# A change to a kernel

A Trainium2 kernel in raw Bass. Each change is traced through the code before it is run; then its result is given, and at the end why.

## The inputs

From the reference program:

~~~python
D_MODEL = 1024
BATCH = 1
SEQ = 1024
DEPTH = 1
CHUNK = 64
WINDOW = 128
WIN_CHUNKS = WINDOW // CHUNK
KEY_BLOCK = WIN_CHUNKS * CHUNK
HEAD_DIM = 64
ATTN_WIDTH = D_MODEL // 2
N_Q_HEADS = ATTN_WIDTH // HEAD_DIM
N_KV_HEADS = 2
Q_PER_KV = N_Q_HEADS // N_KV_HEADS
KV_WIDTH = N_KV_HEADS * HEAD_DIM
POOL_WIDTH = D_MODEL - ATTN_WIDTH
POOL_WINDOWS = (2, 4, 8, 16)
N_POOL_GROUPS = len(POOL_WINDOWS)
POOL_GROUP_DIM = POOL_WIDTH // N_POOL_GROUPS
IN_WIDTH = ATTN_WIDTH + 2 * KV_WIDTH + POOL_WIDTH
MIX_WIDTH = ATTN_WIDTH + POOL_WIDTH
D_FF = -(-8 * D_MODEL // (3 * 256)) * 256
N_BUCKETS = 32
MAX_DISTANCE = 128
EPS = 1e-6
NEG_INF = -1e30
N_MOD = 6
kernel_name = "hybrid_swa_sink_pool_block"
_drawn_inputs = setup_inputs
def setup_inputs(seed: int = 0) -> dict:
    key = jax.random.key(seed)
    ks = jax.random.split(key, 20)
    f32 = jnp.float32
    nrm = lambda k, shape, s: jax.random.normal(k, shape, f32) * s
    return {
        "x": nrm(ks[0], (BATCH, SEQ, D_MODEL), 1.0),
        "c": nrm(ks[1], (BATCH, D_MODEL), 1.0),
        "w_ada": nrm(ks[2], (DEPTH, D_MODEL, N_MOD * D_MODEL), 0.5 * D_MODEL ** -0.5),
        "b_ada": nrm(ks[3], (DEPTH, N_MOD * D_MODEL), 0.1),
        "norm1_gain": 1.0 + nrm(ks[4], (DEPTH, D_MODEL), 0.05),
        "w_in": nrm(ks[5], (DEPTH, D_MODEL, IN_WIDTH), D_MODEL ** -0.5),
        "q_gain": 1.0 + nrm(ks[6], (DEPTH, HEAD_DIM), 0.05),
        "k_gain": 1.0 + nrm(ks[7], (DEPTH, HEAD_DIM), 0.05),
        "attn_sinks": nrm(ks[8], (DEPTH, N_Q_HEADS), 0.5),
        "rel_bias_table": nrm(ks[9], (N_BUCKETS, N_Q_HEADS), 0.5),
        "w_pool": nrm(ks[10], (DEPTH, N_POOL_GROUPS, POOL_GROUP_DIM, POOL_GROUP_DIM), POOL_GROUP_DIM ** -0.5),
        "pool_scale": 1.0 + nrm(ks[11], (DEPTH, POOL_WIDTH), 0.1),
        "attn_out_gain": 1.0 + nrm(ks[12], (DEPTH, ATTN_WIDTH), 0.05),
        "pool_out_gain": 1.0 + nrm(ks[13], (DEPTH, POOL_WIDTH), 0.05),
        "w_out": nrm(ks[14], (DEPTH, MIX_WIDTH, D_MODEL), MIX_WIDTH ** -0.5),
        "norm2_gain": 1.0 + nrm(ks[15], (DEPTH, D_MODEL), 0.05),
        "w_gate": nrm(ks[16], (DEPTH, D_MODEL, D_FF), D_MODEL ** -0.5),
        "w_up": nrm(ks[17], (DEPTH, D_MODEL, D_FF), D_MODEL ** -0.5),
        "w_down": nrm(ks[18], (DEPTH, D_FF, D_MODEL), D_FF ** -0.5),
    }
def setup_inputs(seed=0):
    import zlib
    import numpy as np
    out = dict(_drawn_inputs(seed))
    spreads = {}
    factors = {'norm1_gain': 4.099,
     'q_gain': 8.0,
     'k_gain': 8.0,
     'attn_sinks': 8.0,
     'attn_out_gain': 5.202,
     'pool_out_gain': 5.202,
     'norm2_gain': 4.005}
    for name, (base, spread) in spreads.items():
        noise = np.random.default_rng([zlib.crc32(name.encode()), seed]).standard_normal(out[name].shape)
        drawn = base * np.exp(spread * noise) if base else spread * noise
        out[name] = __import__('jax').numpy.asarray(drawn.astype(out[name].dtype))
    for name, factor in factors.items():
        out[name] = (out[name] * factor).astype(out[name].dtype)
    return out
~~~

## The kernel

This version passes the check below. Parts that the changes do not touch are left out, as marked.

~~~python
import math
from contextlib import ExitStack
import numpy as np
import concourse.bass as bass
from concourse import mybir
ALU = mybir.AluOpType
ACT = mybir.ActivationFunctionType
AX = mybir.AxisListType
F32 = mybir.dt.float32
F32R = mybir.dt.float32r
P = 128
EPS = 1e-6
# ... lines 13 to 16 left out
NKV = 2
# ... lines 18 to 35 left out
def build_program(nc, x, c, w_ada, b_ada, norm1_gain, w_in, q_gain, k_gain, attn_sinks, rel_bias_table,
                  w_pool, pool_scale, attn_out_gain, pool_out_gain, w_out, norm2_gain, w_gate, w_up,
                  w_down, identity, onehot, inv_count, out):
    SEQ, D = x.shape[1], x.shape[2]
    NT = SEQ // P
    KT = D // P
# ... lines 42 to 50 left out
    HALF = 512
# ... lines 52 to 60 left out
    with ExitStack() as ctx:
# ... lines 62 to 67 left out
        vcol = sb("vcol", [P, 96])
        mod_col = sb("mod_col", [P, 4, KT])
        g1bc = sb("g1bc", [P, D])
        g2bc = sb("g2bc", [P, D])
# ... lines 72 to 93 left out
        KB = 1024
        BASE = nc.sbuf_base
# ... lines 96 to 98 left out
        GU = XIN + 32 * KB
# ... lines 100 to 110 left out
        (qkv, p_sb, sq_qk, ss_qk, ms_qk, rs_qk, qn, kn, kT, bias, pext, win_a, win_b, mix_p, wpl, qbd, v_nat,
         v_mix, s_sb, pt_sb, nmax, nmax0, sinkin, sinkex, rowsum, den, rden, sinks, nsinks, mT, sq_m, sq_s,
         acc) = row_of(
# ... lines 114 to 123 left out
            ("acc", [P, 2, D]))
# ... lines 125 to 131 left out
        m_raw = place("m_raw", [P, KT, SEQ], BASE + 32 * KB)
        h_lo = place("h_lo", [P, KT, SEQ], BASE + 32 * KB, F32R)
        wo_hi = place("wo_hi", [P, KT, D], BASE + 64 * KB, F32R)
        wo_raw = place("wo_raw", [P, KT, D], RAW)
        wo_lo = place("wo_lo", [P, KT, D], RAW, F32R)
# ... lines 137 to 143 stand in the diff
        ring = [[place(f"ring{m}{b}", [P, 2, KT // 2, P], (GU + (40 + 4 * m) * KB, BASE + (64 + 4 * m) * KB)[b], F32R)
                 for b in range(2)] for m in range(2)]
        s1 = [place(f"s1_{m}", [P, KT // 2, P], BASE + (72 + 2 * m) * KB) for m in range(2)]
        s2 = [place(f"s2_{m}", [P, KT // 2, P], BASE + (76 + 2 * m) * KB) for m in range(2)]
        s3 = [place(f"s3_{m}", [P, KT // 2, P], BASE + (96 + 2 * m) * KB) for m in range(2)]
        bs = place("bs", [P, KT // 2, 2, HALF], BASE + 80 * KB, F32R)
        bs2 = [place(f"bs2_{h}", [P, KT // 2, HALF], BASE + (104 + 16 * h) * KB, F32R) for h in range(2)]
        p1s = [place(f"p1s_{m}", [P, HALF], BASE + (100 + 2 * m) * KB) for m in range(2)]
        u2s = [place(f"u2s_{m}", [P, HALF], BASE + (112 + 2 * m) * KB) for m in range(2)]
        u3s = [place(f"u3s_{m}", [P, HALF], BASE + (116 + 2 * m) * KB) for m in range(2)]
        silu_sb = g1bc[:, HALF:]
        act_hi = place("act_hi", [P, 2, SEQ], GU, F32R)
        act_lo = place("act_lo", [P, 2, SEQ], GU + 8 * KB, F32R)
        wd_hi = place("wd_hi", [P, 2, D], BASE + 104 * KB, F32R)
        wd_lo = place("wd_lo", [P, 2, D], GU + 16 * KB, F32R)
        raw_d = place("raw_d", [P, 2, D], BASE + 120 * KB)
        ps = ctx.enter_context(nc.psum_tensor("ps", [P, 8, HALF], F32))
        def bank(b):
            return ps[:, b, :]
# ... lines 163 to 167 left out
        QG = BA + 6 * KT
        KG = QG + 1
        NV = KG + 1
        SCALE1, SHIFT1, GATE1, SHIFT2, SCALE2, GATE2 = 1, 0, 2, 3, 4, 5
        BG = (GATE1, SCALE2, SHIFT2)
        ADA = (SCALE1, SHIFT1, *BG, GATE2)
# ... lines 174 to 177 left out
        SUMMED = {2: GATE1, 4: SCALE2, 6: SHIFT2}
        assert sum(FOLDS) == len(BG) * KT
        HALF0 = (0, 1, 3, 5)
        HALF1 = (2, 4, 6, 7)
        TILES = HALF0 + HALF1
        PARTNER = dict(zip(HALF1, HALF0))
# ... lines 184 to 190 stand in the diff
        assert len(STG_ORDER) == 8
        def tok(t):
            u = TILES.index(t)
            return slice(u * P, (u + 1) * P)
        NPROD = 7
        A11, A12, S2, S3, A22, S1, S4 = range(NPROD)
        GA, GB, GC = (0, 1), (2, 3), (4, 5)
# ... lines 198 to 200 left out
        gate_in = sem("gate_in")
# ... lines 202 to 250 left out
        qT_done, kT_done, pT_done = sem("qT_done"), sem("kT_done"), sem("pT_done")
        qT_evac, kT_evac, pT_evac = sem("qT_evac"), sem("kT_evac"), sem("pT_evac")
# ... lines 253 to 268 left out
        mhi_done, mlo_done = sem("mhi_done"), sem("mlo_done")
        oa_chain, op_chain = sem("oa_chain"), sem("op_chain")
# ... lines 271 to 274 left out
        t_rows, t_sum, t_hi, t_lo = sem("t_rows"), sem("t_sum"), sem("t_hi"), sem("t_lo")
        stg_out = [sem(f"stg_out{b}") for b in range(2)]
        t_back, t_out = sem("t_back"), sem("t_out")
        bs_in, bs_used = sem("bs_in"), sem("bs_used")
        a_sum, a_hi, a_lo = sem("a_sum"), sem("a_hi"), sem("a_lo")
        prod_done, p1_copied, taken = sem("prod_done"), sem("p1_copied"), sem("taken")
# ... lines 281 to 295 left out
        def a_block(m, o):
            f, k = {A11: (0, 0), A12: (0, 1), A22: (1, 1)}[o]
# ... lines 298 to 300 left out
        def a_source(m, o):
            return {S1: s1, S2: s2, S3: s3, S4: s2}[o][m][:, :, :] if o in (S1, S2, S3, S4) else a_block(m, o)
        SUMS = ((S1, 0), (S3, 0), (S1, 1), (S3, 1), (S2, 0), (S2, 1), (S4, 0), (S4, 1))
        def summed(p, o, m):
            return 8 * p + SUMS.index((o, m)) + 1
        def prod(p, o, m):
            return 2 * NPROD * p + 2 * o + m + 1
# ... lines 308 to 316 stand in the diff
                return stg[STG_ORDER.index((t, w)) % 2][:, low]
            cols = slice(HALF1.index(t) * P, (HALF1.index(t) + 1) * P)
            if w == T3:
                return bs[:, :, low, cols]
            if w == T4:
                return bs2[low][:, :, cols]
            k = slice(0, KT // 2) if w == T1 else slice(KT // 2, KT)
# ... lines 324 to 326 left out
        def _(sp):
            sp.dma_start(ident[:, :], identity).then_inc(c_in, 16)
            sp.dma_start(vrow[0:KT, :], c[0].rearrange("(r p) -> r p", p=P)).then_inc(c_in, 16)
            for v, mm in enumerate((SCALE1, SHIFT1)):
                for k in range(KT):
# ... lines 332 to 337 stand in the diff
                    sp.wait_ge(ada_used, n - RING + 1)
                sp.dma_start(piece_view(n), wa_d[k * P:(k + 1) * P, mm * D:(mm + 1) * D]).then_inc(stage_in[n % RING], 16)
                if (mm, k) == (GATE1, KT - 1):
                    for j in range(KT // 2):
# ... lines 342 to 345 left out
            def load_raw(p, m, first=False):
                if not first:
                    sp.wait_ge(a_sum, summed(p - 1, S4, m))
                sp.dma_start(raw_w[m][:, :, :], (wg_d, wu_d)[m][:, bass.ds(p * 2 * P, 2 * P)].rearrange(
                    "(k p) n -> p k n", p=P)).then_inc(raw_in[m], 16)
            def load_stream(p, n, first=False):
                for k in range(KT // 2):
                    if k < KT // 2 - 1:
                        sp.wait_ge(bs_used, (KT // 2 - 1) * (3 * p + n - 2) + k + 1)
                    elif first:
                        sp.wait_ge(prod_done, prod(0, S3, 1))
                    else:
                        sp.wait_ge(prod_done, (prod(p, S4, 1) - 2 * NPROD, prod(p, S3, 1), prod(p, A22, 1))[n])
                    sp.dma_start(bs[:, k].bitcast(F32), bs_dram[n][:, k]).then_inc(bs_in, 16)
# ... lines 360 to 399 left out
            store_stage(2, T3)
            store_stage(2, T4)
            store_stage(2, B22)
            sp.wait_ge(g2_acc_done, 1)
            load_raw(0, 0, first=True)
            load_raw(0, 1, first=True)
            store_stage(4, T3)
            store_stage(4, T4)
            store_stage(4, B22)
# ... lines 409 to 411 left out
            sp.dma_start(bs[:, :, :, 0:2 * P].bitcast(F32), bs_dram[0][:, :, :, 0:2 * P]).then_inc(t_back, 16)
            for h in range(2):
                sp.dma_start(bs2[h][:, :, 0:2 * P].bitcast(F32), bs_dram[1][:, :, h, 0:2 * P]).then_inc(t_back, 16)
            store_direct(6, T3)
# ... lines 416 to 429 stand in the diff
                load_stream(p, 0)
                load_down(p)
                if not last:
                    load_raw(p + 1, 0)
                    load_raw(p + 1, 1)
# ... lines 435 to 444 left out
        def _(act):
# ... lines 446 to 452 left out
            act.activation(cact[:, 0, :], bank(3)[:, 0:KT], ACT.Exp, scale=-1.0).then_inc(cexp_done, 1)
# ... lines 454 to 465 left out
            def norm_x(t):
# ... lines 467 to 469 left out
                xt = xn[:, t % 2, :]
                act.activation(xt, x_st[:, t % 2, :], ACT.Square, accum_out=ssx[:, t:t + 1]).then_inc(ssx_done, 1)
                act.wait_ge(rsx_done, t + 1)
                act.activation(xt, x_st[:, t % 2, :], ACT.Copy, scale=rsx[:, t:t + 1]).then_inc(xn_done, 1)
                if t + 2 < NT:
                    load_x(t + 2)
            def h_high(t):
# ... lines 477 to 479 left out
                act.activation(ht_hi[:, t % 2].rearrange("p k t -> p (k t)"), xn[:, t % 2, :], ACT.Copy).then_inc(hhi_done, 1)
            def wi_high(j):
                act.wait_ge(piece_in[j], 16)
                act.activation(wi_hi[:, j, :], wi_raw[:, j, :], ACT.Copy).then_inc(wi_hi_done, 1)
            def h_rows_act(t, k0, k1):
                act.wait_ge(xT_done, t + 1)
                for k in range(k0, k1):
                    last = act.activation(xn[:, t % 2, k * P:(k + 1) * P], x_transposed(t, k), ACT.Identity,
                                          scale=a1[:, k:k + 1], bias=mod_col[:, 1, k:k + 1])
# ... lines 489 to 514 left out
            act.dma_start(invc[:, :, :], inv_count.partition_broadcast(P)).then_inc(const_in, 16)
# ... lines 516 to 523 left out
            def evac_pt(t, ch):
# ... lines 525 to 527 left out
                act.activation(pt_sb[:, ch], bank4(5 + ch), ACT.Copy).then_inc(pt_evac, 1)
            def evac_o(t, ch):
# ... lines 530 to 534 left out
                for h in range(2):
                    last = act.activation(mT[h * HD:(h + 1) * HD, 0:NPR, ch * CHUNK:(ch + 1) * CHUNK],
                                          o[h * HD:(h + 1) * HD, :, h, :], ACT.Copy)
                last.then_inc(o_evac, 1)
            def exps(a, ch):
                act.wait_ge(nmax_done, 2 * a + ch + 1)
                for r in range(NPR):
# ... lines 542 to 547 stand in the diff
            def split_m(t):
                act.wait_ge(piece_in[t], 32)
                act.activation(h_hi[:, :, tok(t)], m_raw[:, :, tok(t)], ACT.Copy).then_inc(mhi_done, 1)
            def wo_high(k):
                act.wait_ge(wo_scaled, k + 1)
                act.activation(wo_hi[:, k, :], wo_raw[:, k, :], ACT.Copy).then_inc(wo_hi_done, 1)
            for it in range(NT + 2):
                a, z = it - 1, it - 2
# ... lines 556 to 564 stand in the diff
                        act.wait_ge(qkn_done, it)
                    act.activation(qkv[:, 0:QW], bank(2), ACT.Copy).then_inc(q_evac, 1)
                    if it >= 1:
                        act.wait_ge(ssqk_done, it)
                    act.wait_ge(q_evac, it + 1)
                    act.activation(sq_qk[:, 0:NQ, :].rearrange("p h d -> p (h d)"), qkv[:, 0:QW], ACT.Square)
                if 0 <= z:
# ... lines 572 to 575 left out
                    act.activation(mT[:, NPR:KT, :], bank4(7), ACT.Copy).then_inc(y_evac, 1)
# ... lines 577 to 583 left out
                if 0 <= a < NT:
# ... lines 585 to 587 left out
                    else:
                        act.wait_ge(set_pool, 2)
                    for h in range(2):
                        hp = slice(h * HD, (h + 1) * HD)
                        last = act.activation(qbd[hp, :, :, h, :],
# ... lines 593 to 611 stand in the diff
                    split_m(0)
                    evac_o(z, 0)
                    exps(a, 0)
                if 0 <= z:
                    evac_o(z, 1)
# ... lines 617 to 626 left out
                if it < NT:
# ... lines 628 to 630 left out
                    act.activation(qkv[:, QW:], bank(4)[:, 0:KVW], ACT.Copy).then_inc(kv_evac, 1)
# ... lines 632 to 641 left out
                if it < NT:
# ... lines 643 to 645 left out
                    act.activation(p_sb[:, :], bank(3), ACT.Copy).then_inc(p_evac, 1)
# ... lines 647 to 651 left out
            def a_high(p, o, m, par, first=False):
                if o in (S1, S2, S3, S4):
                    act.wait_ge(a_sum, summed(p, o, m))
                else:
                    act.wait_ge(raw_in[m], 16 * p + 16)
                slot_free(act, p, o, m, first)
                act.activation(ring[m][(par + o) % 2][:, 0], a_source(m, o), ACT.Copy).then_inc(a_hi, 1)
            def copy_p1(p, m, first=False):
                act.wait_ge(prod_done, prod(p, A11, m))
                if not first:
                    act.wait_ge(actlo_done, 4 * p - 2)
                act.activation(p1s[m][:, :], bank(GA[m]), ACT.Copy).then_inc(p1_copied, 1)
            def silu_c11(p, first=False):
                act.wait_ge(prod_done, prod(p, A12, 0))
# ... lines 666 to 668 left out
            def silu_in_place(buf, p, number):
                act.wait_ge(taken, 10 * p + number)
                act.activation(buf[0][:, :], buf[0][:, :], ACT.Silu).then_inc(silu_done, 1)
            def act_high(src, q, n, p, number):
                act.wait_ge(gated_done, 4 * p + number)
                act.activation(act_hi[:, q, n * HALF:(n + 1) * HALF], src, ACT.Copy).then_inc(acthi_done, 1)
            def down_high(p, first=False):
                if not first:
                    act.wait_ge(down_chain, 2 * NT * p)
                for q in range(2):
                    act.wait_ge(wd_scaled, 2 * p + q + 1)
                    act.activation(wd_hi[:, q, :], raw_d[:, q, :], ACT.Copy).then_inc(wd_hi_done, 1)
            def h2_high(t):
                act.wait_ge(h2_evac, t + 1)
                act.activation(h_hi[:, :, tok(t)], xn2[XBUF[t]][:, :].rearrange("p (k t) -> p k t", k=KT),
                               ACT.Copy).then_inc(h2hi_done, 1)
# ... lines 685 to 690 left out
            def t_high(t, w):
                if w == B22:
                    act.wait_ge(t_rows, HALF1.index(t) + 1)
                else:
                    act.wait_ge(t_sum, 4 * HALF1.index(t) + (T3, T1, T2, T4).index(w) + 1)
                if (t, w) in STG_ORDER:
                    c = STG_ORDER.index((t, w))
                    if c >= 2:
                        act.wait_ge(stg_out[c % 2], 32 * (c // 2))
                act.activation(t_dest(t, w, 0), t_source(t, w), ACT.Copy).then_inc(t_hi, 1)
# ... lines 701 to 707 left out
            def norm_x1(t):
                act.wait_ge(rs2_done, t + 1)
                act.activation(xn2[XBUF[t]][:, :], x1[:, t, :], ACT.Copy, scale=rs2[:, t:t + 1]).then_inc(xn2_done, 1)
            split_m(2)
            evac_ssm(NT - 1)
            for t in range(NT - 1):
                if t - 1 in HALF1:
                    h2_rows_act(t - 1)
                square_x1(t)
                if t - 1 in HALF0:
                    h2_high(t - 1)
                if t + 3 < NT:
                    split_m(t + 3)
                norm_x1(t)
                if t - 1 in HALF1:
                    t_high(t - 1, T3)
# ... lines 724 to 730 stand in the diff
                    a_high(0, A11, 1, 0, first=True)
# ... lines 732 to 749 stand in the diff
            t_high(6, T4)
            t_high(7, T4)
# ... lines 752 to 761 stand in the diff
            def second_half(p, par, last=False):
                a_high(p, S4, 0, par)
                silu_in_place(p1s, p, 5)
                a_high(p, S4, 1, par)
                act_high(p1s[1][:, :], 1, 0, p, 2)
                if not last:
                    a_high(p + 1, A11, 0, 1 - par)
                silu_in_place(u3s, p, 7)
                if not last:
                    a_high(p + 1, A11, 1, 1 - par)
                act_high(u3s[1][:, :], 1, 1, p, 3)
                if not last:
                    a_high(p + 1, A12, 0, 1 - par)
                silu_in_place(u2s, p, 9)
                if not last:
                    a_high(p + 1, A12, 1, 1 - par)
# ... lines 778 to 804 left out
        def _(pool):
# ... lines 806 to 817 left out
            def rsqrt_mean(dst, mean, src, n, done):
                link(pool.tensor_scalar(mean, src, 1.0 / n, EPS, ALU.mult, ALU.add))
                pool.tensor_tensor(dst, mean, mhalf[:, 0:src.shape[-1]], ALU.pow).then_inc(done, 1)
# ... lines 821 to 826 left out
            def m_low(t):
                pool.wait_ge(mhi_done, t + 1)
                pool.tensor_tensor(h_lo[:, :, tok(t)], m_raw[:, :, tok(t)], h_hi[:, :, tok(t)].bitcast(F32),
                                   ALU.subtract).then_inc(mlo_done, 1)
# ... lines 831 to 866 left out
            def scale_down(p):
                pool.wait_ge(rd_in, 16 * p + 16)
                for q in range(2):
                    pool.tensor_tensor(raw_d[:, q, :], raw_d[:, q, :], g2bc[:, :], ALU.mult).then_inc(wd_scaled, 1)
            def low_down(p):
                for q in range(2):
                    pool.wait_ge(wd_hi_done, 2 * p + q + 1)
                    pool.tensor_tensor(wd_lo[:, q, :], raw_d[:, q, :], wd_hi[:, q, :].bitcast(F32),
                                      ALU.subtract).then_inc(wd_lo_done, 1)
# ... lines 876 to 884 left out
        def _(dve):
# ... lines 886 to 895 left out
            def small_vectors():
                dve.wait_ge(vcol_ps, 1)
                link(dve.tensor_copy(vcol[:, 0:NV], bank(7)[:, 0:NV]))
                dve.tensor_scalar(vcol[:, QG:QG + 1], vcol[:, QG:QG + 1], HD ** -0.5, None, ALU.mult).then_inc(vcol_done, 1)
# ... lines 900 to 928 left out
            def fold_gate2(k):
                dve.wait_ge(stage_in[k % 3], 16 * (len(pieces) // RING + k // 3 + 1))
                if k == 0:
                    dve.tensor_scalar(g2_acc[:, :], g2_stage[:, 0, :], cact[:, 0, 0:1], None, ALU.mult).then_inc(g2_used, 1)
                    return
                dve.wait_ge(g2_used, k)
                dve.scalar_tensor_tensor(out=g2_acc[:, :], in0=g2_stage[:, k % 3, :], scalar=cact[:, 0, k:k + 1],
                                         in1=g2_acc[:, :], op0=ALU.mult, op1=ALU.add
                                         ).then_inc(g2_used if k < KT - 1 else g2_acc_done, 1)
            def take_gate2():
                dve.wait_ge(g2_red_done, 1)
                dve.wait_ge(gate_in, 32)
# ... lines 941 to 944 left out
            def take(mm, banks):
                order = ADA.index(mm)
                dve.wait_ge(red_done, order + 1)
                if mm == GATE1:
                    dve.wait_ge(gate_in, 32)
# ... lines 950 to 977 left out
            def scale_wo(it):
                for k in SCALED[it]:
                    dve.wait_ge(wo_in[k // 4], 16 * 4)
                    dve.scalar_tensor_tensor(out=wo_raw[:, k, :], in0=wo_raw[:, k, :], scalar=gmix[:, k:k + 1],
                                             in1=g1bc[:, :], op0=ALU.mult, op1=ALU.mult).then_inc(wo_scaled, 1)
            def wo_low(k):
                dve.wait_ge(wo_hi_done, k + 1)
                dve.tensor_tensor(wo_lo[:, k, :], wo_raw[:, k, :], wo_hi[:, k, :].bitcast(F32),
                                  ALU.subtract).then_inc(wo_lo_done, 1)
            def mixed_sum(t, part):
                if part == 0:
                    dve.wait_ge(rsm_done, t + 1)
                    dve.wait_ge(xres_in[t // 4], 16)
                    dve.wait_ge(oa_chain, t + 1)
                    done = x1a_done
                else:
                    dve.wait_ge(op_chain, t + 1)
                    dve.wait_ge(x1a_done, t + 1)
                    done = x1_done
                b = out_banks(t, part)
                dve.scalar_tensor_tensor(out=x1[:, t, :], in0=ps[:, b:b + 2, :].rearrange("p a b -> p (a b)"),
                                         scalar=rsm[:, t, part:part + 1], in1=x1[:, t, :], op0=ALU.mult,
                                         op1=ALU.add).then_inc(done, 1)
# ... lines 1001 to 1006 left out
            def h_low(t):
# ... lines 1008 to 1010 left out
                dve.tensor_tensor(ht_lo[:, t % 2].rearrange("p k t -> p (k t)"), xn[:, t % 2, :],
                                  ht_hi[:, t % 2].rearrange("p k t -> p (k t)").bitcast(F32),
                                  ALU.subtract).then_inc(hlo_done, 1)
            def wi_low(j):
                dve.wait_ge(wi_hi_done, j + 1)
                dve.tensor_tensor(wi_lo[:, j, :], wi_raw[:, j, :], wi_hi[:, j, :].bitcast(F32),
                                  ALU.subtract).then_inc(wi_lo_done, 1)
            def h_low_first(half, high, done):
                dve.wait_ge(high, 1)
                ks = slice(half * KT // 2, (half + 1) * KT // 2)
                dve.tensor_tensor(ht_lo[:, 0, ks].rearrange("p k t -> p (k t)"), xn[:, 0, half * HALF:(half + 1) * HALF],
                                  ht_hi[:, 0, ks].rearrange("p k t -> p (k t)").bitcast(F32),
                                  ALU.subtract).then_inc(done, 1)
# ... lines 1024 to 1040 left out
            for it in range(NT + 2):
# ... lines 1042 to 1101 left out
                if it < NT:
                    dve.wait_ge(rsqk_done, it + 1)
                    if it >= 1:
                        dve.wait_ge(kT_done, it)
# ... lines 1106 to 1133 left out
            def h2_rows(t):
                dve.wait_ge(x2T_done, t + 1)
                count = KT // 2 if t in HALF1 else KT
                for k in range(count):
                    if t in HALF1 and k == count - 1:
                        dve.wait_ge(t_rows, HALF1.index(t) + 1)
                    last = dve.tensor_scalar(xn2[XBUF[t]][:, k * P:(k + 1) * P], ps[:, 4 + k // 4, (k % 4) * P:(k % 4 + 1) * P],
                                             a2[:, k:k + 1], mod_col[:, 3, k:k + 1], ALU.mult, ALU.add)
                last.then_inc(h2_evac, 1)
            def h2_low(t):
                dve.wait_ge(h2hi_done, HALF0.index(t) + 1)
                dve.tensor_tensor(h_lo[:, :, tok(t)], xn2[XBUF[t]][:, :].rearrange("p (k t) -> p k t", k=KT),
                                  h_hi[:, :, tok(t)].bitcast(F32), ALU.subtract).then_inc(h2_done, 1)
            def t_sums(t):
                xt, xs = xn2[XBUF[t]], xn2[XBUF[PARTNER[t]]]
# ... lines 1149 to 1155 stand in the diff
                dve.tensor_tensor(xs[:, lo], xt[:, up], xt[:, lo], ALU.subtract).then_inc(t_sum, 1)
            def t_sum4(t):
                xs = xn2[XBUF[PARTNER[t]]]
                lo, up = slice(0, HALF), slice(HALF, D)
                dve.wait_ge(t_sum, 4 * HALF1.index(t) + 3)
                dve.tensor_tensor(xs[:, up], xs[:, up], xs[:, lo], ALU.subtract).then_inc(t_sum, 1)
            def t_low(t, w):
                dve.wait_ge(t_hi, T_ORDER.index((t, w)) + 1)
                dve.tensor_tensor(t_dest(t, w, 1), t_source(t, w), t_dest(t, w, 0).bitcast(F32), ALU.subtract
                                  ).then_inc(t_lo, 1)
            def a_low(p, o, m, par):
                dve.wait_ge(a_hi, prod(p, o, m))
                r = ring[m][(par + o) % 2]
                dve.tensor_tensor(r[:, 1], a_source(m, o), r[:, 0].bitcast(F32), ALU.subtract).then_inc(a_lo, 1)
            def a_sum13(p, m, first=False):
                dve.wait_ge(raw_in[m], 16 * p + 16)
                if not first:
                    dve.wait_ge(a_lo, prod(p - 1, S1, m))
                dve.tensor_tensor(s1[m][:, :, :], a21(m), a_block(m, A22), ALU.add).then_inc(a_sum, 1)
                dve.tensor_tensor(s3[m][:, :, :], a_block(m, A11), a21(m), ALU.subtract).then_inc(a_sum, 1)
            def a_sum2(p, m, first=False):
                dve.wait_ge(a_sum, summed(p, S1, m))
                if not first:
                    dve.wait_ge(a_lo, prod(p - 1, S4, m))
                dve.tensor_tensor(s2[m][:, :, :], s1[m][:, :, :], a_block(m, A11), ALU.subtract).then_inc(a_sum, 1)
            def a_sum4(p, m):
                dve.wait_ge(a_lo, prod(p, A22, m))
                dve.tensor_tensor(s2[m][:, :, :], a_block(m, A12), s2[m][:, :, :], ALU.subtract).then_inc(a_sum, 1)
            def take_sum(dst, src, m, banks, p, o):
                dve.wait_ge(prod_done, prod(p, o, m))
                dve.tensor_tensor(dst[m][:, :], src[m][:, :], bank(banks[m]), ALU.add).then_inc(taken, 1)
            def gate(dst, silu, up, p, number):
                dve.wait_ge(silu_done, 4 * p + number)
                dve.tensor_tensor(dst, silu, up, ALU.mult).then_inc(gated_done, 1)
            def act_low(src, q, n, p, number):
                dve.wait_ge(acthi_done, 4 * p + number)
                cols = slice(n * HALF, (n + 1) * HALF)
                dve.tensor_tensor(act_lo[:, q, cols], src, act_hi[:, q, cols].bitcast(F32), ALU.subtract
                                  ).then_inc(actlo_done, 1)
            def add_down(p, j):
                u, n = j // NH, j % NH
                dve.wait_ge(down_chain, NT * NH * p + j + 1)
                xt = x1[:, TILES[u], n * HALF:(n + 1) * HALF]
                dve.tensor_tensor(xt, xt, bank(DB[j % 4]), ALU.add).then_inc(down_evac, 1)
            def m_low(t):
                dve.wait_ge(mhi_done, t + 1)
# ... lines 1202 to 1248 stand in the diff
            a_low(0, S3, 1, 0)
            t_low(6, T4)
            t_low(7, T4)
            dve.wait_ge(p1_copied, 1)
            take_sum(u2s, p1s, 0, GB, 0, S2)
            a_low(0, A22, 0, 0)
# ... lines 1255 to 1267 stand in the diff
            gate(silu_sb, silu_sb, bank(GA[1]), 0, 1)
            act_low(silu_sb, 0, 0, 0, 1)
            a_sum13(1, 0)
            a_sum13(1, 1)
            take_gate2()
            def second_half(p, par, last=False):
                take_sum(p1s, p1s, 0, GB, p, A22)
                a_low(p, S4, 0, par)
                take_sum(p1s, p1s, 1, GB, p, A22)
                dve.wait_ge(taken, 10 * p + 6)
                gate(p1s[1][:, :], p1s[0][:, :], p1s[1][:, :], p, 2)
                a_low(p, S4, 1, par)
                act_low(p1s[1][:, :], 1, 0, p, 2)
                if not last:
                    a_sum2(p + 1, 0)
                take_sum(u3s, u3s, 0, GC, p, S1)
# ... lines 1284 to 1287 left out
                dve.wait_ge(taken, 10 * p + 8)
# ... lines 1289 to 1296 left out
                dve.wait_ge(taken, 10 * p + 10)
# ... lines 1298 to 1336 left out
        def _(pe):
            def mm3(dst, s_hi, s_lo, m_hi, m_lo, start, stop, onto=False):
                pe.matmul(dst, s_hi, m_hi, start=start, stop=False, skip_group_check=onto)
                pe.matmul(dst, s_hi, m_lo, start=False, stop=False, skip_group_check=onto)
                return pe.matmul(dst, s_lo, m_hi, start=False, stop=stop, skip_group_check=onto)
# ... lines 1342 to 1449 left out
            def out_chain(t, part):
# ... lines 1451 to 1456 left out
                last.then_inc((oa_chain, op_chain)[part], 1)
            for it in range(NT + 2):
                a, z = it - 1, it - 2
                if it == NT + 1:
                    keep_busy(12)
                    pe.wait_ge(mlo_done, 1)
# ... lines 1463 to 1491 left out
                if it == NT + 1:
                    pe.wait_ge(mlo_done, 2)
# ... lines 1494 to 1500 left out
                if 0 <= a < NT:
# ... lines 1502 to 1506 left out
                    last.then_inc(kT_done, 1)
# ... lines 1508 to 1518 left out
                if 0 <= a < NT:
                    pe.wait_ge(qT_evac, a + 1)
                    pe.wait_ge(kT_evac, a + 1)
# ... lines 1522 to 1552 left out
            for t in range(1, NT):
                if t + 1 < NT:
                    pe.wait_ge(mlo_done, t + 2)
# ... lines 1556 to 1563 left out
                if t == NT - 3:
                    pe.wait_ge(g2_acc_done, 1)
                    for n in range(NH):
                        last = pe.matmul(bank(6 + n), ones[:, :], g2_acc[:, n * HALF:(n + 1) * HALF], start=True, stop=True)
                    last.then_inc(g2_red_done, 1)
            def product(p, o, m, par, dst, start, tokens, k0):
                pe.wait_ge(a_lo, prod(p, o, m))
                r = ring[m][(par + o) % 2]
                for k in range(KT // 2):
# ... lines 1573 to 1588 stand in the diff
            def products_a(p, par, first=False):
                for m in range(2):
                    if first:
                        pe.wait_ge(h2_done, 4)
                        pe.wait_ge(x1a_done, NT)
                    else:
                        pe.wait_ge((silu_done, gated_done)[m], 4 * p - 3)
                    product(p, A11, m, par, GA, True, FIRST, 0)
                if first:
                    transpose_x2(NT - 1)
                for m in range(2):
                    pe.wait_ge(p1_copied, 2 * p + m + 1)
                    product(p, A12, m, par, GA, False, FIRST, KT // 2)
            def products_b(p, par, first=False):
                for m in range(2):
                    if first:
                        pe.wait_ge(t_lo, T_ORDER.index((7, T2)) + 1)
                        pe.wait_ge(x1_done, NT)
                    else:
                        pe.wait_ge(taken, 10 * p - 5 + m)
                    product(p, S2, m, par, GB, True, SECOND, KT // 2)
                if first:
                    pe.wait_ge(t_back, 16 * 3)
# ... lines 1612 to 1624 stand in the diff
                    pe.wait_ge(down_evac, NT * NH * p)
                for m in range(2):
# ... lines 1627 to 1633 stand in the diff
                    u, n = j // NH, j % NH
                    if j in (0, NT * NH // 2):
                        pe.wait_ge(actlo_done, 4 * p + (2 if j == 0 else 4))
                    if j == 2:
                        pe.wait_ge(taken, 10 * p + 10)
                    if j >= 4:
                        pe.wait_ge(down_evac, NT * NH * p + j - 3)
                    for q in range(2):
                        rows = slice(u * P, (u + 1) * P)
                        col = slice(n * HALF, (n + 1) * HALF)
                        last = mm3(bank(DB[j % 4]), act_hi[:, q, rows], act_lo[:, q, rows],
# ... lines 1645 to 1674 left out
~~~

## The check

Each version is built for the chip and then run in the instruction-level simulator with its race detector on. The run must end, and the outputs must be finite and agree with the reference within bounds. A version can fail by a data race, a semaphore race, a deadlock, NaN or inf, wrong values, a read of memory that it has not written, or a refusal by the build. The simulator fills memory that was never written with NaN and refuses most reads of bytes that still belong to an earlier tile.

## Change 1, to the kernel above

~~~diff
--- before.py
+++ after.py
@@ -137,7 +137,6 @@
         x1 = place("x1", [P, NT, D], XIN)
         xn2 = [place(f"xn2_{b}", [P, D], GU + 4 * b * KB) for b in range(4)]
         stg = [place(f"stg{b}", [P, 2, KT // 2, P], GU + (16 + 4 * b) * KB, F32R) for b in range(2)]
-        tmp3 = g1bc[:, 0:HALF]
         g2_stage = place("g2_stage", [P, 3, D], GU + 24 * KB)
         g2_acc = place("g2_acc", [P, D], GU + 40 * KB)
         raw_w = [place("raw_g", [P, KT, 2 * P], GU + 24 * KB), place("raw_u", [P, KT, 2 * P], GU + 32 * KB)]
@@ -184,7 +183,7 @@
         XBUF = (0, 1, 2, 3, 0, 2, 1, 0)
         T3, T2, T4, T1, B22 = "T3", "T2", "T4", "T1", "B22"
         T_ORDER = [(t, w) for t in (2, 4) for w in (T3, T4, T2, T1, B22)] + [
-            (6, T3), (6, T2), (7, T2), (7, T3), (6, T4), (7, T4), (6, T1), (7, T1), (6, B22), (7, B22)]
+            (6, T2), (7, T2), (6, T3), (7, T3), (6, T4), (7, T4), (6, B22), (7, B22), (6, T1), (7, T1)]
         STREAMED = (T3, T4, B22)
         STG_ORDER = [x for x in T_ORDER if x[1] == B22 or x[1] in STREAMED and x[0] < 6]
         FOLD2 = {1: (0, 1), 2: (2, 3, 4), 4: (5, 6, 7)}
@@ -308,9 +307,11 @@
         def slot_free(eng, p, o, m, first):
             if not first or o >= 2:
                 eng.wait_ge(prod_done, prod(p, o, m) - 4)
+        def tmp3(t):
+            return g1bc[:, HALF:] if t == 7 else g1bc[:, 0:HALF]
         def t_source(t, w):
             xt, xs = xn2[XBUF[t]], xn2[XBUF[PARTNER[t]]]
-            v = {T3: tmp3, T1: xt[:, 0:HALF], B22: xt[:, HALF:], T2: xs[:, 0:HALF], T4: xs[:, HALF:]}[w]
+            v = {T3: tmp3(t), T1: xt[:, 0:HALF], B22: xt[:, HALF:], T2: xs[:, 0:HALF], T4: xs[:, HALF:]}[w]
             return v.rearrange("p (k t) -> p k t", k=KT // 2)
         def t_dest(t, w, low):
             if (t, w) in STG_ORDER:
@@ -332,6 +333,8 @@
                     sp.dma_start(first_view(v, k), wa_d[k * P:(k + 1) * P, mm * D:(mm + 1) * D]).then_inc(ada_in[v][k], 16)
             for j in range(KT):
                 sp.dma_start(wi_raw[:, j, :], win_d[j * P:(j + 1) * P, :]).then_inc(piece_in[j], 16)
+            sp.dma_start(g1bc[:, :], b_ada[0, GATE1 * D:(GATE1 + 1) * D].partition_broadcast(P)).then_inc(gate_in, 16)
+            sp.dma_start(g2bc[:, :], b_ada[0, GATE2 * D:(GATE2 + 1) * D].partition_broadcast(P)).then_inc(gate_in, 16)
             sp.wait_ge(red_done, 1)
             for n, (mm, k) in enumerate(pieces):
                 if n >= RING:
@@ -416,14 +419,14 @@
             store_direct(7, T3)
             store_direct(6, T4)
             store_direct(7, T4)
-            load_raw(1, 0)
-            load_raw(1, 1)
             store_stage(6, B22)
             store_stage(7, B22)
             sp.wait_ge(t_out, 32 * 4)
             sp.wait_ge(stg_out[0], 32 * 4)
             sp.wait_ge(stg_out[1], 32 * 4)
             load_stream(0, 2, first=True)
+            load_raw(1, 0)
+            load_raw(1, 1)
             sp.wait_ge(prod_done, prod(0, A22, 1))
             load_down(0, first=True)
             def pair_loads(p, last=False):
@@ -542,6 +545,13 @@
                     act.activation(s_sb[:, ch, r, :], s_sb[:, ch, r, :], ACT.Exp,
                                    bias=nmax[:, ch, r:r + 1], accum_out=rowsum[:, ch, r:r + 1])
                 act.activation(sinkex[:, ch, :], sinkin[:, ch, :], ACT.Exp).then_inc(exp_done, 1)
+            def evac_k(a):
+                act.wait_ge(kT_done, a + 1)
+                kps = bank(6)[:, 0:2 * P].rearrange("p (k c q) -> p k c q", k=NKV, c=2)
+                for ch in range(2):
+                    last = act.activation(kT[:, :, a % 2 + 2 * ch, :], kps[:, :, ch, :], ACT.Copy,
+                                          scale=vcol[:, KG:KG + 1])
+                last.then_inc(kT_evac, 1)
             def evac_ssm(t):
                 act.wait_ge(ssm_ps, t + 1)
                 act.activation(ssm[:, t, :], bank(4)[:, KVW:KVW + 2], ACT.Copy).then_inc(ssm_done, 1)
@@ -556,9 +566,6 @@
                 if it == NT:
                     act.wait_ge(p_chain, NT)
                     wo_high(0)
-                if it == 1:
-                    act.dma_start(g1bc[:, :], b_ada[0, GATE1 * D:(GATE1 + 1) * D].partition_broadcast(P)).then_inc(gate_in, 16)
-                    act.dma_start(g2bc[:, :], b_ada[0, GATE2 * D:(GATE2 + 1) * D].partition_broadcast(P)).then_inc(gate_in, 16)
                 if it < NT:
                     act.wait_ge(q_chain, it + 1)
                     if it >= 1:
@@ -593,19 +600,16 @@
                                               bank(5).rearrange("p (r c q) -> p r c q", r=NPR, c=2)[hp],
                                               ACT.Copy, scale=vcol[hp, QG:QG + 1])
                     last.then_inc(qT_evac, 1)
+                    if a == 0:
+                        evac_k(a)
                     act.wait_ge(pT_done, a + 1)
                     if a >= 2:
                         act.wait_ge(mixp_done, a - 1)
                     act.activation(pext[:, a % 2, :, HALO:], bank4(7), ACT.Copy).then_inc(pT_evac, 1)
                 if 0 <= z and it != NT:
                     evac_o(z, 0)
-                if 0 <= a < NT:
-                    act.wait_ge(kT_done, a + 1)
-                    kps = bank(6)[:, 0:2 * P].rearrange("p (k c q) -> p k c q", k=NKV, c=2)
-                    for ch in range(2):
-                        last = act.activation(kT[:, :, a % 2 + 2 * ch, :], kps[:, :, ch, :], ACT.Copy,
-                                              scale=vcol[:, KG:KG + 1])
-                    last.then_inc(kT_evac, 1)
+                if 1 <= a < NT:
+                    evac_k(a)
                 if it == NT:
                     wo_high(2)
                     wo_high(3)
@@ -724,7 +728,6 @@
                     t_high(t - 1, T4)
                     t_high(t - 1, T2)
                     t_high(t - 1, T1)
-                    t_high(t - 1, B22)
                 if t == 5:
                     act.wait_ge(g2_red_done, 1)
                     a_high(0, A11, 0, 0, first=True)
@@ -732,18 +735,19 @@
                     act.wait_ge(oa_chain, NT)
                     a_high(0, A12, 0, 0, first=True)
                     a_high(0, A12, 1, 0, first=True)
+                if t - 1 in HALF1:
+                    t_high(t - 1, B22)
             h2_rows_act(6)
             square_x1(7)
-            act.wait_ge(t_back, 16 * 3)
-            t_high(6, T3)
             copy_p1(0, 0, first=True)
             a_high(0, S2, 0, 0, first=True)
             norm_x1(7)
             copy_p1(0, 1, first=True)
             h2_rows_act(7)
+            a_high(0, S2, 1, 0, first=True)
             t_high(6, T2)
-            a_high(0, S2, 1, 0, first=True)
             t_high(7, T2)
+            t_high(6, T3)
             t_high(7, T3)
             a_high(0, S3, 0, 0, first=True)
             a_high(0, S3, 1, 0, first=True)
@@ -752,10 +756,10 @@
             silu_c11(0, first=True)
             a_high(0, A22, 0, 0, first=True)
             a_high(0, A22, 1, 0, first=True)
+            t_high(6, B22)
+            t_high(7, B22)
             t_high(6, T1)
             t_high(7, T1)
-            t_high(6, B22)
-            t_high(7, B22)
             a_high(0, S1, 0, 0, first=True)
             a_high(0, S1, 1, 0, first=True)
             act_high(silu_sb, 0, 0, 0, 1)
@@ -1149,7 +1153,7 @@
                 n = 4 * HALF1.index(t)
                 lo, up = slice(0, HALF), slice(HALF, D)
                 dve.wait_ge(h2_evac, t + 1)
-                dve.tensor_tensor(tmp3, xt[:, up], xt[:, lo], ALU.subtract).then_inc(t_sum, 1)
+                dve.tensor_tensor(tmp3(t), xt[:, up], xt[:, lo], ALU.subtract).then_inc(t_sum, 1)
                 dve.wait_ge(t_sum, n + 1)
                 dve.tensor_tensor(xt[:, lo], xt[:, lo], xs[:, lo], ALU.subtract).then_inc(t_sum, 1)
                 dve.wait_ge(t_sum, n + 2)
@@ -1202,47 +1206,49 @@
                 dve.tensor_tensor(h_lo[:, :, tok(t)], m_raw[:, :, tok(t)], h_hi[:, :, tok(t)].bitcast(F32),
                                   ALU.subtract).then_inc(mlo_done, 1)
             mixed_sum(0, 1)
-            for t in range(1, NT):
-                if t + 1 < NT:
-                    mixed_sum(t + 1, 0)
+            dve.wait_ge(mlo_done, 3)
+            m_low(3)
+            for t in range(1, NT - 1):
+                mixed_sum(t + 1, 0)
+                mixed_sum(t, 1)
+                h2_rows(t - 1)
                 if t == NT - 2:
-                    a_low(0, A11, 0, 0)
-                    a_low(0, A11, 1, 0)
-                    dve.wait_ge(oa_chain, NT)
-                    a_low(0, A12, 0, 0)
-                    a_low(0, A12, 1, 0)
                     a_sum13(0, 0, first=True)
-                    a_sum13(0, 1, first=True)
-                mixed_sum(t, 1)
-                if t + 2 < NT:
-                    m_low(t + 2)
-                if t < NT - 1:
-                    h2_rows(t - 1)
-                    if t == NT - 2:
-                        a_sum2(0, 0, first=True)
-                    if t - 1 in HALF0:
-                        h2_low(t - 1)
-                    else:
-                        t_sums(t - 1)
-                        t_sum4(t - 1)
-                        t_low(t - 1, T3)
-                        t_low(t - 1, T4)
-                        t_low(t - 1, T2)
-                        t_low(t - 1, T1)
-                        t_low(t - 1, B22)
-                    for k in FOLD2.get(t, ()):
-                        fold_gate2(k)
+                if t - 1 in HALF0:
+                    h2_low(t - 1)
+                    if t + 3 < NT:
+                        m_low(t + 3)
+                else:
+                    t_sums(t - 1)
+                    t_sum4(t - 1)
+                    if t + 3 < NT:
+                        m_low(t + 3)
+                    t_low(t - 1, T3)
+                    t_low(t - 1, T4)
+                    t_low(t - 1, T2)
+                    t_low(t - 1, T1)
+                    if t == NT - 3:
+                        a_low(0, A11, 0, 0)
+                        a_low(0, A11, 1, 0)
+                        a_low(0, A12, 0, 0)
+                        a_low(0, A12, 1, 0)
+                    t_low(t - 1, B22)
+                for k in FOLD2.get(t, ()):
+                    fold_gate2(k)
+            a_sum13(0, 1, first=True)
+            mixed_sum(7, 1)
+            h2_rows(6)
+            a_sum2(0, 0, first=True)
             a_sum2(0, 1, first=True)
-            h2_rows(6)
             t_sums(6)
             t_sum4(6)
-            t_low(6, T3)
             a_low(0, S2, 0, 0)
             h2_rows(7)
             t_sums(7)
+            a_low(0, S2, 1, 0)
             t_low(6, T2)
-            a_low(0, S2, 1, 0)
             t_low(7, T2)
+            t_low(6, T3)
             t_low(7, T3)
             t_sum4(7)
             a_low(0, S3, 0, 0)
@@ -1255,13 +1261,13 @@
             dve.wait_ge(p1_copied, 2)
             take_sum(u2s, p1s, 1, GB, 0, S2)
             a_low(0, A22, 1, 0)
+            t_low(6, B22)
+            t_low(7, B22)
             a_sum4(0, 0)
             a_sum4(0, 1)
+            take_sum(u3s, p1s, 0, GB, 0, S3)
             t_low(6, T1)
             t_low(7, T1)
-            take_sum(u3s, p1s, 0, GB, 0, S3)
-            t_low(6, B22)
-            t_low(7, B22)
             take_sum(u3s, p1s, 1, GB, 0, S3)
             a_low(0, S1, 0, 0)
             a_low(0, S1, 1, 0)
@@ -1573,16 +1579,29 @@
                     last = mm3(bank(dst[m]), r[:, 0, k, :], r[:, 1, k, :], h_hi[:, k0 + k, tokens], h_lo[:, k0 + k, tokens],
                                start and k == 0, k == KT // 2 - 1, not start)
                 last.then_inc(prod_done, 1)
-            def stream_product(p, o, m, par, dst, start, n, direct=None):
+            def streamed_products(p, o, par, dst, n, direct=None):
+                for m in range(2):
+                    pe.wait_ge(a_lo, prod(p, o, m))
+                if not direct:
+                    pe.wait_ge(bs_in, 64 * (3 * p + n - 1))
+                for k in range(KT // 2):
+                    b_hi, b_lo = (bs2[0][:, k, :], bs2[1][:, k, :]) if direct == T4 else (bs[:, k, 0, :], bs[:, k, 1, :])
+                    for m in range(2):
+                        r = ring[m][(par + o) % 2]
+                        last = mm3(bank(dst[m]), r[:, 0, k, :], r[:, 1, k, :], b_hi, b_lo, False, k == KT // 2 - 1, True)
+                        if k == KT // 2 - 1:
+                            last.then_inc(prod_done, 1)
+                        elif m == 1 and direct != T4:
+                            last.then_inc(bs_used, 1)
+            def stream_product(p, o, m, par, dst, n, direct=None):
                 pe.wait_ge(a_lo, prod(p, o, m))
                 if m == 0 and not direct:
                     pe.wait_ge(bs_in, 64 * (3 * p + n - 1))
                 r = ring[m][(par + o) % 2]
                 for k in range(KT // 2):
-                    b_hi, b_lo = (bs2[0][:, k, :], bs2[1][:, k, :]) if direct == T4 else (bs[:, k, 0, :], bs[:, k, 1, :])
-                    last = mm3(bank(dst[m]), r[:, 0, k, :], r[:, 1, k, :], b_hi, b_lo,
-                               start and k == 0, k == KT // 2 - 1, not start)
-                    if m == 1 and k < KT // 2 - 1 and direct != T4:
+                    last = mm3(bank(dst[m]), r[:, 0, k, :], r[:, 1, k, :], bs[:, k, 0, :], bs[:, k, 1, :],
+                               False, k == KT // 2 - 1, True)
+                    if m == 1 and k < KT // 2 - 1:
                         last.then_inc(bs_used, 1)
                 last.then_inc(prod_done, 1)
             FIRST, SECOND = slice(0, HALF), slice(HALF, SEQ)
@@ -1612,13 +1631,12 @@
                     pe.wait_ge(t_lo, T_ORDER.index((7, T3)) + 1)
                 for m in range(2):
                     pe.wait_ge(taken, 10 * p + 1 + m)
-                    stream_product(p, S3, m, par, GB, False, 0, T3 if first else None)
+                    stream_product(p, S3, m, par, GB, 0, T3 if first else None)
             def products_c(p, par, first=False):
                 if first:
                     pe.wait_ge(t_lo, T_ORDER.index((7, T4)) + 1)
-                for m in range(2):
-                    pe.wait_ge(taken, 10 * p + 3 + m)
-                    stream_product(p, A22, m, par, GB, False, 1, T4 if first else None)
+                pe.wait_ge(taken, 10 * p + 4)
+                streamed_products(p, A22, par, GB, 1, T4 if first else None)
                 if first:
                     pe.wait_ge(t_lo, T_ORDER.index((7, T1)) + 1)
                 else:
@@ -1627,7 +1645,7 @@
                     product(p, S1, m, par, GC, True, SECOND, 0)
                 for m in range(2):
                     pe.wait_ge(taken, 10 * p + 7 + m)
-                    stream_product(p, S4, m, par, GC, False, 2)
+                    stream_product(p, S4, m, par, GC, 2)
             def down(p):
                 pe.wait_ge(wd_lo_done, 2 * p + 2)
                 for j in range(NT * NH):
~~~

### Trace

**Step 1. Hunks in order.**
- `tmp3` becomes `tmp3(t)`: t=7 uses `g1bc[:, HALF:]`, the bytes of `silu_sb`; other t use the lower half.
- `T_ORDER` is permuted for t=6, 7. It feeds the `t_hi`/`t_lo` indices and `STG_ORDER`.
- The `g1bc`/`g2bc` bias DMAs move from ACT (`it == 1`) to SP, still on `gate_in`.
- SP: `load_raw(1, *)` moves behind `load_stream(0, 2)`.
- ACT: `evac_k` is factored out and runs before the pT wait when a=0.
- ACT: `t_high(.., B22)` moves behind the first `a_high` calls; `act.wait_ge(t_back, 16 * 3)` goes; the tail is reordered.
- DVE: loop rewritten, `m_low` earlier, `a_low`/`a_sum` moved, an explicit `oa_chain` wait dropped, tail reordered.
- PE: A22 becomes `streamed_products`, interleaved over m; `stream_product` loses `start`.

**Step 2. T_ORDER against issue order.** `t_low` waits `t_hi >= T_ORDER.index + 1`, so ACT must follow the list. Positions 10..19 are 6T2, 7T2, 6T3, 7T3, 6T4, 7T4, 6B22, 7B22, 6T1, 7T1. ACT's tail issues exactly these, with the unchanged T4 pair between the S3 highs and `silu_c11`. DVE's tail issues the same sequence. For t=4, B22 still comes after T3, T4, T2, T1. `STG_ORDER` stays (2,T3),(2,T4),(2,B22),(4,T3),(4,T4),(4,B22),(6,B22),(7,B22): eight entries, same parity. The orders agree.

**Step 3. Can silu overwrite tmp3(7) too early?** `silu_c11(0)` on ACT writes `g1bc[:, HALF:]`, which `t_low(7, T3)` on DVE reads. ACT's own `t_high(7, T3)` is earlier in its queue. Its waits after `prod_done` are partly left out. However, ACT runs `t_high(7, T4)` first, which waits `t_sum >= 4*3+4 = 16`. The sixteenth increment comes from `t_sum4(7)`, issued on DVE directly after `t_low(7, T3)`. The Trainium skill's VectorE page has strict FIFO and a pipeline flush between ops, so the read has ended by then. `scale_wo`, an earlier user of the upper half, is DVE too. Closed by the `t_sum` 16 wait.

The lower half: `t_sums(6)` overwrites tmp3 of t=4 after `t_low(4, T3)`, which itself waited for ACT's high.

**Step 4. Dropped `t_back` wait.** `t_high(6, T3)` writes `bs` at BASE+80..96 KB, columns 256:384. The `t_back` DMA writes columns 0:256, disjoint. The region also carries `wo_hi` rows k=4..7, read by `out_chain(7, 1)`. Does anything still hold ACT back? `copy_p1(0, 0)` precedes and waits `prod_done >= 1`, set by A11, which PE issues after its whole out_chain loop; matmuls complete in program order by the TensorE page. The same wait protects `p1s`, `bs2` and `h_hi` tok(6). PE keeps its own `t_back` wait before S3. No hazard.

**Step 5. DVE m_low counts.** `m_low(3)` now runs before the loop, with `dve.wait_ge(mlo_done, 3)` placing its increment behind the first three. `split_m(3)` comes at ACT t=0 after `square_x1(0)`, fed by `mixed_sum(0, 1)`, already issued. Then t=1 gives m_low(4), t=2 m_low(5), t=3 m_low(6), t=4 m_low(7). PE at t wants `mlo_done >= t+2`: 3, 4, ..., 8 at t=6, each supplied at least one DVE trip earlier. `m_low(4)` needs `split_m(4)`, after ACT's `h2_high(0)`, which needs `h2_rows(0)`, issued before it on DVE. No cycle.

**Step 6. a_low inside DVE t=5.** `a_low(0, A12, *)` waits for ACT's `a_high`, which waits `oa_chain >= 8`. That is `out_chain(7, 0)` at PE t=6, needing `mlo_done` 8 (DVE t=4). Its own waits are left out; bank release for part 0 would come from `mixed_sum(6, 0)`, issued first at DVE t=5. PE t=5 also needs `g2_acc_done`, from the folds at t=4. ACT reaches that point after `norm_x1(5)`, fed by `mixed_sum(5, 1)`, also before the `a_low` calls. No cycle among the printed lines.

The A12 ring slots lie on `wo_hi` k=0,1; `a_low` follows `a_hi`, which follows `oa_chain` 8. `s1_0` covers part of `wo_hi` k=2: `a_sum13(0, 0)` comes after `mixed_sum(7, 0)`, which waits `oa_chain` 8. The dropped wait is covered twice.

**Step 7. a_sum numbering.** SUMS wants S1_0, S3_0, S1_1, S3_1, S2_0, S2_1, S4_0, S4_1. DVE issues a_sum13(0,0), a_sum13(0,1), a_sum2(0,0), a_sum2(0,1), then a_sum4 twice: 1..8 match.

**Step 8. xn2 reuse.** `norm_x1(7)` on ACT overwrites `xn2_0`, whose upper half `t_low(4, B22)` reads, now later at DVE t=5. The norm waits `rs2_done` 8, behind `square_x1(7)`, hence `mixed_sum(7, 1)`, issued after the loop. `norm_x1(6)` overwrites `xn2_1` (T2/T4 of 4) behind `mixed_sum(6, 1)` at t=6. `act_high(silu_sb, 0, 0)` lands on `xn2_0` lower, T1 of 7; it waits `gated_done`, issued after `t_low(7, T1)`. All ordered.

**Step 9. Tail cycles.** ACT: copy_p1(0,0), a_high S2_0 (`a_sum` 5, `prod_done` 1), norm_x1(7), copy_p1(0,1), h2_rows_act(7). PE: A11 twice, then transpose 7. DVE: h2_rows(6), sums, a_low S2_0, h2_rows(7). Each wait points backwards. `t_high(6, B22)` needs `stg_out[0] >= 96`, from stores c=0,2,4, all earlier on SP. It terminates.

**Step 10. streamed_products.** Order per k is m=0, then m=1; increments on `prod_done` are m=0, then m=1, so 9 and 10 as `prod` says. Unless `direct` is T4, `bs_used` rises after m=1 for k=0..2, when both readers have passed: three per stream. Banks 2 and 3 continue with start False, as before. DVE reading bank 2 at `prod_done` 9 meets PE only on bank 3. The wait `taken >= 10p+4` needs both S3 takes; for p=0 what stands between them is the T1 lows, none needing the A22 product. The steady first half is left out; its take 4 must precede take 5, and the S1 slots need only S3.

**Step 11. SP order.** `load_stream(0, 2)` wants `bs_used` 1..3 and `prod_done` 8, all from S3, which needs none of the moved `load_raw(1, *)`. Then `a_sum` 7, 8 follow. `a_sum13(1, 0)` on DVE comes after `gate`, past these. No cycle.

**Step 12. Gate loads and evac_k.** `g1bc` is its own allocation; any scratch use before `it == 1` would be in unseen lines. The sum stays at 32 with both waits at 32. `evac_k(0)` reads bank 6 after `kT_done` 1 with the same operands. PE's order around kT and pT is left out, but its printed score waits on `kT_evac` come after kT is done.

**Step 13. Weighing.** No printed line yields a fault. The riskiest new access is `tmp3(7)` on the bytes of `silu_sb`, closed by `t_high(7, T4)` waiting `t_sum` 16 behind `t_low(7, T3)`. Residual risk is an early cycle or race in the unseen lines around `g1bc` or PE's kT order. The forecast is a pass.

Verdict before the run: it passes the check (chance of passing: 85 in 100).

### Result

The version passed the check. It also gave the right result on a Trainium2 chip.

## Why change 1 passed

A near version failed with a semaphore race:

~~~text
SemaphoreRace: DVE (I-2723) increments semaphore 212:mlo_done from 3 to 4 and is not ordered after PE (I-5087)'s wait for it >= 3, which can be met by Pool (I-1941) (incremented it to 3) and also by this update: on hardware the wait may pass after either.
~~~

From that version to this one:

~~~diff
--- before.py
+++ after.py
@@ -1207,4 +1207,5 @@
                                   ALU.subtract).then_inc(mlo_done, 1)
             mixed_sum(0, 1)
+            dve.wait_ge(mlo_done, 3)
             m_low(3)
             for t in range(1, NT - 1):
~~~

`mlo_done` has two incrementers: Pool's `m_low`, which the message shows reaching 3, and DVE's `m_low` from tile 3 on. PE waits by count, `pe.wait_ge(mlo_done, t + 2)`, so at t=1 it needs 3 and takes that to mean Pool's three low parts are written.

The change moves DVE's `m_low(3)` ahead of the loop. Its own `dve.wait_ge(mhi_done, t + 1)` proves ACT's high parts, not Pool's third low part. Without another wait, DVE's increment could stand in for Pool's third, and PE could go on before that low part of `h_lo` is written. The near version's message names this: DVE's 3-to-4 increment against PE's wait for 3, which Pool's increment or DVE's can meet.

`dve.wait_ge(mlo_done, 3)` holds `m_low(3)` until Pool's three have landed, so only Pool can meet the wait for 3. Every later increment is DVE's, in queue order.

In the starting kernel `m_low(3)` followed `mixed_sum(2, 0)` and `mixed_sum(1, 1)`, which wait `oa_chain` 3 and `op_chain` 2. Those likely lie behind PE's wait for 3; part of that PE code is left out.

The deciding rule comes from the message: a counted wait must not be reachable both by the increment it is meant to count and, in its place, by an unordered increment from another engine. The passing version also gave the right result on the chip; no chip run of the near version is shown.

The trace in hindsight. The forecast was right. Step 5 decided it: it read `dve.wait_ge(mlo_done, 3)` as "placing its increment behind the first three". It did not say that PE's wait for 3 could otherwise be met by DVE, and Step 13 ranked `tmp3(7)` as the riskiest access instead.

Step 3 misquotes its page: the VectorE page has the flush, and adds that a next op that is not held starts earlier; strict FIFO stands on the TensorE and PSUM pages. The recounts agree: `t_sum` 16, `prod_done` 9 and 10, `stg_out[0]` 96, and `mlo_done` 3 to 8.

Steps 3, 6, 10 and 12 rested partly on left-out lines: waits in `silu_c11`, the `out_chain` waits, the steady first half, earlier use of `g1bc`, and PE's order around kT. The pass settles those doubts for this version.

To carry over. When a change moves an increment earlier on a semaphore that two engines raise, check that it is still ordered after the other engine's increments that a counted wait relies on, or after that wait itself; a wait for the data it reads need not give that order.
